# A change to a kernel

A Trainium2 kernel in raw Bass. Each change is traced through the code before it is run; then its result is given, and at the end why.

## The inputs

From the reference program:

~~~python
D_MODEL = 1024
BATCH = 1
SEQ = 256
DEPTH = 2
GLA_HEADS = 4
GLA_VW = D_MODEL // 2
GLA_DV = GLA_VW // GLA_HEADS
GLA_KW = GLA_VW // 2
GLA_DK = GLA_KW // GLA_HEADS
GLA_LORA = 16
GLA_TAU = 16.0
GLA_CHUNK = 64
RWKV_W = D_MODEL - GLA_VW
RWKV_HEAD = 64
RWKV_HEADS = RWKV_W // RWKV_HEAD
RWKV_W_LORA = 32
RWKV_A_LORA = 32
RWKV_G_LORA = 96
RWKV_LNX_EPS = 64e-5
ATT_HEADS = 8
ATT_HEAD = D_MODEL // ATT_HEADS
IDX_HEADS = 8
IDX_DIM = 64
TOPK_MAX = 256
Q_BLOCK = 128
ROPE_THETA = 10000.0
NEG = -1e30
PEER_HEADS = 8
PEER_DKEY = 128
PEER_NKEYS = 128
PEER_N_EXPERTS = PEER_NKEYS * PEER_NKEYS
PEER_TOPK = 16
PEER_TOKEN_BLOCK = 128
DN_ALPHA = (2 * DEPTH) ** 0.25
DN_BETA = (8 * DEPTH) ** -0.25
LN_EPS = 1e-5
N_EVEN = (DEPTH + 1) // 2
N_ODD = DEPTH // 2
GLA_SPLITS = (GLA_KW, GLA_KW, GLA_VW, GLA_VW, GLA_LORA)
RWKV_SPLITS = (RWKV_W, RWKV_W, RWKV_W, RWKV_W_LORA, RWKV_A_LORA, RWKV_G_LORA)
GLA_IN = sum(GLA_SPLITS)
RWKV_IN = sum(RWKV_SPLITS)
F32 = jnp.float32
def setup_inputs(seed=0):
    out = dict(first_inputs(seed))
    for name, value in second_inputs(seed + 1).items():
        if name != "x":
            out[name + "_2"] = value
    return out
def setup_inputs(seed=0):
    import zlib
    import numpy as np
    out = dict(_drawn_inputs(seed))
    spreads = {}
    factors = {'gla_a_b': 3.246,
     'rwkv_w2': 8.0,
     'rwkv_lnx_b': 2.705,
     'norm_mix_g_2': 3.392,
     'conv_b_2': 11.827,
     'conv_ln_g_2': 18.013,
     'conv_ln_b_2': 16.28,
     'hgrn_onorm_g_2': 8.0,
     'norm_xa_g_2': 8.0,
     'norm_mem_g_2': 7.655,
     'router_group_b_2': 64.0,
     'router_expert_b_2': 43.904,
     'final_norm_g_2': 7.858,
     'norm_ffn_g_2': 8.0,
     'router_group_w_2': 3.857,
     'router_expert_w_2': 3.713,
     'moe_w_gate_2': 3.492,
     'moe_w_up_2': 3.306,
     'moe_w_down_2': 3.3}
    for name, (base, spread) in spreads.items():
        noise = np.random.default_rng([zlib.crc32(name.encode()), seed]).standard_normal(out[name].shape)
        drawn = base * np.exp(spread * noise) if base else spread * noise
        out[name] = jnp.asarray(drawn.astype(out[name].dtype))
    for name, factor in factors.items():
        out[name] = (out[name] * factor).astype(out[name].dtype)
    return out
~~~

## The kernel

This version passes the check below. Parts that the changes do not touch are left out, as marked.

~~~python
from contextlib import ExitStack
import numpy as np
import concourse.bass as bass
from concourse import mybir
ALU = mybir.AluOpType
ACT = mybir.ActivationFunctionType
AXX = mybir.AxisListType.X
F32 = mybir.dt.float32
U32 = mybir.dt.uint32
I32 = mybir.dt.int32
F32R = mybir.dt.float32r
P = 128
T = 256
TT = T // P
D = 1024
KD = D // P
# ... lines 17 to 23 left out
RMS_EPS = 1e-6
NEG = -1e30
TAKEN = -3e38
NKEYS = 128
# ... lines 28 to 32 left out
JC = 2
TG = 32
JG = 8
PEER_SLOTS = NKEYS // JC
# ... lines 37 to 56 left out
for _name, _n in [("gla_w2", 256), ("w2", 512), ("a2", 512), ("g2", 512), ("router", KD * 36)]:
# ... lines 58 to 62 left out
for _name, _n in [("ident", 128), ("iota", 128),
# ... lines 64 to 66 left out
                  ("causal", 512), ("ones", 128)]:
    CONST[_name] = (_at, _n)
# ... lines 69 to 75 stand in the diff
SEQ = {}
_n = 0
for _i, _name in enumerate(FIX):
    SEQ[_name] = _n
    _n += 1
SEQ["moe"] = _n
# ... lines 82 to 111 left out
def two_blocks(nc, x, mem, consts, cols, rows, small, subk, wfix, peer, moe, gtab, ctab, kvtab, out):
# ... lines 113 to 128 left out
    arena = nc.alloc_sbuf_tensor("arena", [P, 23800], F32)
# ... lines 130 to 133 left out
    def A(off, *shape):
        n = 1
        for d in shape:
            n *= d
        v = arena[:, off:off + n]
        if len(shape) == 2:
            return v.rearrange("p (a b) -> p a b", a=shape[0])
        if len(shape) == 3:
            return v.rearrange("p (a b c) -> p a b c", a=shape[0], b=shape[1])
        return v
# ... lines 144 to 156 left out
    def bank(b, *shape):
        v = ps[:, b, :]
        n = 1
        for d in shape:
            n *= d
        v = v[:, 0:n] if shape else v
        if len(shape) == 2:
            return v.rearrange("p (a b) -> p a b", a=shape[0])
        if len(shape) == 3:
            return v.rearrange("p (a b c) -> p a b c", a=shape[0], b=shape[1])
        return v
# ... lines 168 to 176 left out
    def S(name):
        if name not in sems:
            sems[name] = nc.alloc_semaphore(name)
        return sems[name]
    full = [S(f"slot{s}_loaded") for s in range(NSLOT)]
    used = {"gqk": ("ein_mm", 2), "gsm": ("ein_mm", 4), "gv": ("ein_mm", 6), "gg": ("ein_mm", 8),
            "rr": ("ein_mm", 10), "rk": ("ein_mm", 12), "rv": ("ein_mm", 14),
            "eo0": ("eo_mm", 1), "eo1": ("eo_mm", 2),
            "oqi": ("odd_tensor", 1), "okv": ("odd_tensor", 2), "oq0": ("odd_tensor", 3), "oq1": ("odd_tensor", 4),
            "oo0": ("odd_tensor", 14), "oo1": ("odd_tensor", 15),
            "co": ("yc_mm", 1), "ho": ("yr_mm", 2), "mo0": ("mo_mm", 1), "mo1": ("mo_mm", 2),
            "xq0": ("xa_mm", 2), "xq1": ("xa_mm", 4), "xk0": ("memory_mm", 6), "xk1": ("memory_mm", 8),
            "xv0": ("memory_mm", 10), "xv1": ("memory_mm", 12), "xo0": ("xo_mm", 1), "xo1": ("xo_mm", 2)}
    for n, name in enumerate(["w2a", "w2g", "w2q", "w2f", "w2i", "w2gr", "w2gc0", "w2gc1", "w2gq0", "w2gq1"]):
        used[name] = ("in2_mm", 2 * n + 2)
# ... lines 192 to 198 stand in the diff
        ["xt0", "ct0", "xtp0", "xto", "oqt", "xtp1", "xt1", "mt", "xxt", "xft"])}
    EVEN_ACT = {step: n + 1 for n, step in enumerate(
        ["act_gz", "act_gz2", "gla_l", "gla_exp", "rw_small", "rw_sig", "rw_sig2", "rw_g", "rw_nrm", "rw_exp"])}
    EVEN_DVE = {step: n + 1 for n, step in enumerate(
        ["gla_z", "gla_b", "gla_qk", "rw_mix", "gla_state", "rw_free", "rw_sq", "rw_L", "rw_sq2", "rw_rk", "rw_tilde"])}
    ODD_PE = {"oin_mm": 1, "oi_mm": 5, "os_mm": 6, "ol_mm": 8, "opt_mm": 10, "oo_mm": 11, "oout_mm": 14}
# ... lines 205 to 211 stand in the diff
        ins.then_inc(S("dve_step"), 1)
        nc.vector.wait_ge(S("dve_step"), dve_steps[0])
    def pe_transpose_tokens(pe, src, use):
        for tt in range(TT):
# ... lines 216 to 220 left out
    def take_transposed(dve, dst, use, gain=None):
        for tt in range(TT):
            for q in range(2):
                g = 2 * tt + q
                dve.wait_ge(S("rows_turned"), ROWS_T[use] + g + 1)
                if gain is None:
                    dve.tensor_copy(dst[:, 4 * q:4 * q + 4, tt * P:(tt + 1) * P], bank(g, 4, P)).then_inc(S("rows_taken"), 1)
# ... lines 228 to 232 left out
    def pe_channels(pe, w, c0, n, rhs, b, o, kd=KD):
        for k in range(kd):
            last = pe.matmul(ps[0:n, b, o:o + T], w[:, k, c0:c0 + n], rhs[:, k, :], start=(k == 0), stop=(k == kd - 1))
        return last
    def pe_tokens(pe, w, c0, n, lhs, tt, b, kd=KD):
        for k in range(kd):
            last = pe.matmul(ps[:, b, 0:n], lhs[:, k, tt * P:(tt + 1) * P], w[:, k, c0:c0 + n],
                             start=(k == 0), stop=(k == kd - 1))
        return last
    def slot(name, cols_, kd=KD):
        return ring[:, SEQ[name] % NSLOT, 0:kd * cols_].rearrange("p (k n) -> p k n", k=kd)
    def layer_norm_rows(dve, key, n_parts, src, width, eps, tmp):
# ... lines 245 to 248 left out
        dve.tensor_scalar(tmp[:, :, 14:15], tmp[:, :, 13:14], eps, None, ALU.add).then_inc(S("variance"), 1)
        dve.wait_ge(S("deviation"), NORM[key])
# ... lines 251 to 253 left out
    def std_on_scalar(act, key, v):
        act.wait_ge(S("variance"), NORM[key])
        act.activation(v, v, ACT.Sqrt).then_inc(S("deviation"), 1)
    def dve_rms(dve, key, src, width, rs, tmp, dst):
        link(dve.tensor_tensor(tmp, src, src, ALU.mult))
        link(dve.tensor_reduce(rs, tmp, AXX, ALU.add))
        dve.tensor_scalar(rs, rs, 1.0 / width, RMS_EPS, ALU.mult, ALU.add).then_inc(S("variance"), 1)
        dve.wait_ge(S("deviation"), NORM[key])
        link(dve.reciprocal(rs, rs))
        return dve.tensor_tensor(dst, src, along(rs, width), ALU.mult)
# ... lines 264 to 312 left out
    def load_ln_rows(pool, name, free, count):
        pool.wait_ge(free, count)
        o = ROWS[name + "_g"][0]
        pool.dma_start(lnrow[:, :, :].rearrange("p a d -> p (a d)"),
                       rows[0:1, o:o + 2 * D].to_broadcast([P, 2 * D])).then_inc(S("lnrow_in"), 16)
# ... lines 318 to 321 left out
    def even_tensor(pe):
# ... lines 323 to 334 left out
        def pair_of_tiles(name):
            chunk_wait(pe, SEQ[name])
# ... lines 337 to 341 left out
        def two_token_tiles(name):
            chunk_wait(pe, SEQ[name])
            for tt in range(TT):
                pe_tokens(pe, slot(name, 512), 0, 512, xT, tt, turn()).then_inc(mm, 1)
        pair_of_tiles("gqk")
        chunk_wait(pe, SEQ["gsm"])
# ... lines 348 to 350 left out
        pe_channels(pe, w, 16, 32, xT, b, T).then_inc(mm, 1)
        b = turn()
        pe_channels(pe, w, 48, 32, xT, b, 0)
        pe_channels(pe, w, 80, 96, xT, b, T).then_inc(mm, 1)
# ... lines 355 to 364 left out
        for tt in range(TT):
# ... lines 366 to 387 left out
        for tt in range(TT):
# ... lines 389 to 411 left out
        for tt in range(TT):
# ... lines 413 to 416 left out
        for tt in range(TT):
# ... lines 418 to 430 left out
        for tt in range(TT):
# ... lines 432 to 533 left out
        for tt in range(TT):
# ... lines 535 to 547 left out
        for h in range(2):
            name = f"eo{h}"
            chunk_wait(pe, SEQ[name])
# ... lines 551 to 553 left out
    def even_scalar(act):
        mm, ev = S("ein_mm"), S("ein_ev")
        act.wait_ge(mm, 1)
        act.copy(gqT, bank(0, 2, T)).then_inc(ev, 1)
        act.wait_ge(mm, 2)
        act.copy(gkT, bank(1, 2, T)).then_inc(ev, 1)
# ... lines 560 to 562 left out
        act.copy(rsm[0:32, 0, 1:T + 1], ps[0:32, 2, T:2 * T]).then_inc(ev, 1)
        act.wait_ge(mm, 4)
        act.copy(rsm[0:32, 1, 1:T + 1], ps[0:32, 3, 0:T])
        act.copy(rsm[0:96, 2, 1:T + 1], ps[0:96, 3, T:2 * T]).then_inc(ev, 1)
# ... lines 567 to 572 left out
        for g in range(4, 6):
            act.wait_ge(mm, g + 1)
            act.copy(gv[:, g - 4, :], bank(g % 4)).then_inc(ev, 1)
# ... lines 576 to 583 left out
        for g in range(8, 14):
            act.wait_ge(mm, g + 1)
            n, h = (g - 8) // 2, g % 2
            act.copy(raw[n][:, 2 * h:2 * h + 2, 1:T + 1], bank(g % 4, 2, T)).then_inc(ev, 1)
# ... lines 588 to 600 left out
        for tt in range(TT):
# ... lines 602 to 611 left out
        act.wait_ge(S("variance"), NORM["gla"])
        act.activation(ms, ms, ACT.Sqrt).then_inc(S("deviation"), 1)
        mm, ea = S("rw_mm"), S("rw_ea")
        for i in range(4):
# ... lines 616 to 625 left out
            act.copy(vtok[:, :, i * P:(i + 1) * P], bank(1, 4, P)[:, 2:4]).then_inc(ea, 1)
# ... lines 627 to 642 left out
        act.wait_ge(S("variance"), NORM["lnx"])
        act.activation(lst[:, 1, :], lst[:, 1, :], ACT.Sqrt).then_inc(std, 1)
        std_on_scalar(act, "ln0", lnst[:, :, 14:15])
    def even_vector(dve):
# ... lines 647 to 675 left out
        def mix(n):
            name, dst = (("mu_r", r_), ("mu_k", k_), ("mu_v", v_))[n]
# ... lines 678 to 689 left out
        dve.sem_inc(S("even_vector"), 1)
# ... lines 691 to 703 left out
        dve.sem_inc(S("even_vector"), 1)
        mix(1)
        mix(2)
        for tt in range(TT):
# ... lines 708 to 710 left out
        dve.sem_inc(S("even_vector"), 1)
# ... lines 712 to 756 left out
        dve.tensor_scalar(ms, ms, 1.0 / P, LN_EPS, ALU.mult, ALU.add).then_inc(S("variance"), 1)
        dve.wait_ge(S("deviation"), NORM["gla"])
# ... lines 759 to 844 left out
        for tt in range(TT):
# ... lines 846 to 854 left out
        dve.tensor_scalar(lst[:, 1, :], lst[:, 1, :], 1.0 / 64, LNX_EPS, ALU.mult, ALU.add).then_inc(S("variance"), 1)
        v16 = vtok.rearrange("p a (h e) -> p (a h) e", e=64)
        link(dve.tensor_tensor(ysq.rearrange("p a (h e) -> p (a h) e", e=64), v16, along(bonus, 64), ALU.mult))
        dve.wait_ge(S("deviation"), NORM["lnx"])
# ... lines 859 to 875 left out
        dve.sem_inc(S("x_ready"), 1)
# ... lines 877 to 893 left out
    coef_hi, coef_lo = ([AR(o + 512 * m, JC, T) for o in (16384, 8192)] for m in range(2))
    v_hi, v_lo = ([AR(o + 1024 * m, D) for o in (14336, 10240, 12288, 17408)] for m in range(2))
    u_hi, u_lo = ([AR(o + 1024 * m, KD, P) for o in (8192, 17408)] +
# ... lines 897 to 927 stand in the diff
                for k in range(4):
# ... lines 929 to 962 stand in the diff
    h_stored = [S(f"h_stored{q}") for q in range(2)]
    block_in = [S(f"block{q}_loaded") for q in range(2)]
    def three_passes(pe, dst, lhs, rhs, start, stop, **kw):
        (lh, ll), (rh, rl_) = lhs, rhs
        pe.matmul(dst, lh, rh, start=start, stop=False, **kw)
        pe.matmul(dst, lh, rl_, start=False, stop=False, **kw)
        return pe.matmul(dst, ll, rh, start=False, stop=stop, **kw)
# ... lines 970 to 980 left out
    def peer_tensor(pe, l):
        pe.wait_ge(S("x_ready"), 2 * l + 1)
# ... lines 983 to 985 left out
        for name in (f"pq{l}0", f"pq{l}1"):
            chunk_wait(pe, SEQ[name])
            for h in range(2):
                for i in range(2):
                    last = pe_channels(pe, slot(name, 512), (2 * h + i) * P, P, xT, 4 + g, i * T)
# ... lines 991 to 994 left out
        for tt in range(TT):
            for c in range(2):
                q = slice(64 * c, 64 * c + 64)
                for h4 in range(2):
                    for h in range(4):
                        last = pe.matmul(ps[:, 4 * tt + 2 * c + h4, h * P:(h + 1) * P],
# ... lines 1001 to 1008 stand in the diff
                pe.wait_ge(S("h_gelu"), hb + c - 1)
            for j in range(JC):
                m = JC * (hb + c) + j
                pe.wait_ge(S("w1_lo"), m + 1)
                for k in range(KD):
                    last = three_passes(pe, ps[:, c % 2, j * T:(j + 1) * T],
                                        (u_hi[m % NB][:, k, :], u_lo[m % NB][:, k, :]),
                                        (xT_hi[:, k, :], xT_lo[:, k, :]), k == 0, k == KD - 1)
                last.then_inc(S("h_mm"), 1)
# ... lines 1018 to 1034 left out
        def experts_y(c):
            pe.wait_ge(S("coef"), hb + c + 1)
            for j in range(JC):
                m = JC * (hb + c) + j
                pe.wait_ge(S("w2_lo"), m + 1)
                for tt in range(TT):
                    q = slice(tt * P, (tt + 1) * P)
                    for h in range(2):
                        d = slice(512 * h, 512 * h + 512)
                        last = three_passes(pe, bank(4 + 2 * tt + h), (coef_hi[c % 2][:, j, q], coef_lo[c % 2][:, j, q]),
                                            (v_hi[m % NB][:, d], v_lo[m % NB][:, d]),
                                            c == 0 and j == 0, c == PEER_SLOTS - 1 and j == JC - 1)
                last.then_inc(S("y_mm"), 1)
        pe.wait_ge(S("psc_ev"), 8 * l + 8)
# ... lines 1049 to 1080 stand in the diff
                act.wait_ge(*u_loaded(l, c))
            if c >= 2:
                act.wait_ge(S("h_mm"), m - NB + 1)
            act.copy(u_hi[m % NB], u_raw(c, j)).then_inc(S("w1_hi"), 1)
        def gelu(c):
            q = c // BLOCK
            act.wait_ge(S("h_mm"), JC * (hb + c + 1))
            if c % BLOCK == 0 and q >= 2:
                act.wait_ge(h_stored[q % 2], 16 * (8 * l + q // 2))
            at = c % BLOCK * JC
            act.activation(h_out[q % 2][:, at:at + JC, :], bank(c % 2, JC, T), ACT.Gelu).then_inc(S("h_gelu"), 1)
            if c % BLOCK == BLOCK - 1:
                act.wait_ge(S("h_gelu"), hb + c + 1)
# ... lines 1094 to 1106 left out
        def split_v(c, j):
# ... lines 1108 to 1110 left out
            if c == 1:
                act.wait_ge(S("h_mm"), JC * (hb + PEER_SLOTS))
            if c >= 2:
                act.wait_ge(S("y_mm"), m - NB + 1)
            act.copy(v_hi[m % NB], v_raw(c, j)).then_inc(S("w2_hi"), 1)
        def round_coef(c):
            act.wait_ge(S("coef_full"), hb + c + 1)
            if c == 1:
                act.wait_ge(S("h_mm"), JC * (hb + PEER_SLOTS))
            if c >= 2:
                act.wait_ge(S("y_mm"), JC * (hb + c - 1))
            at = c % BLOCK * JC
            act.copy(coef_hi[c % 2], h_in[c // BLOCK % 2][:, at:at + JC, :]).then_inc(S("coef_hi"), 1)
        for c in range(2):
            for j in range(JC):
                split_u(c, j)
        for c in range(PEER_SLOTS):
            if c + 2 < PEER_SLOTS:
                split_u(c + 2, 0)
            if c == PEER_SLOTS - 1:
                split_v(0, 0)
                round_coef(0)
                split_v(0, 1)
# ... lines 1134 to 1157 stand in the diff
            for j in range(JC):
                m = JC * (hb + done) + j
                dve.wait_ge(S("w1_hi"), m + 1)
                dve.tensor_tensor(u_lo[m % NB], u_raw(done, j), u_hi[m % NB].bitcast(F32), ALU.subtract)\
                   .then_inc(S("w1_lo"), 1)
            done += 1
# ... lines 1164 to 1170 stand in the diff
            for r in range(2):
                q = slice(8 * r, 8 * r + 8)
# ... lines 1173 to 1179 left out
                if r == 0:
                    link(last)
                    for i in range(n):
# ... lines 1183 to 1203 stand in the diff
            w = slice(8 * tt, 8 * tt + 8)
            dve.wait_ge(S("sums"), TT * l + tt + 1)
# ... lines 1206 to 1211 left out
        known = done
# ... lines 1213 to 1221 left out
        for n in range(4):
            dve.wait_ge(S("key_picked"), 4 * l + n + 1)
            link(dve.tensor_reduce((slotI, slotJ)[n % 2][:, n // 2, :], oneh[n % 2], AXX, ALU.add))
# ... lines 1225 to 1237 stand in the diff
        dve.tensor_copy(GT, ps[:, 7, 0:T]).then_inc(S("slots_ready"), 1)
        dve.wait_ge(S("slots_ready"), 2 * l + 2)
        def one_hots(g):
            u, t8 = g % 2, slice(8 * g, 8 * g + 8)
            if g >= 2:
                dve.wait_ge(S("g_mm"), gb + g - 1)
# ... lines 1244 to 1250 stand in the diff
        while done < PEER_SLOTS:
            residue_u()
        def product(c):
# ... lines 1254 to 1256 left out
            at = c % BLOCK * JC
            h_ = h_in[b % 2][:, at:at + JC, :].rearrange("p j (c t) -> p j c t", t=TG)
            dve.tensor_tensor(h_, h_, g_in[b % 2][:, :, at:at + JC, :].rearrange("p c j t -> p j c t"), ALU.mult)\
               .then_inc(S("coef_full"), 1)
        def residue_v(c, j):
            m = JC * (hb + c) + j
            dve.wait_ge(S("w2_hi"), m + 1)
            dve.tensor_tensor(v_lo[m % NB], v_raw(c, j), v_hi[m % NB].bitcast(F32), ALU.subtract).then_inc(S("w2_lo"), 1)
        def residue_coef(c):
            at = c % BLOCK * JC
            dve.wait_ge(S("coef_hi"), hb + c + 1)
            dve.tensor_tensor(coef_lo[c % 2], h_in[c // BLOCK % 2][:, at:at + JC, :], coef_hi[c % 2].bitcast(F32),
                              ALU.subtract).then_inc(S("coef"), 1)
        for c in range(PEER_SLOTS):
            product(c)
# ... lines 1272 to 1277 stand in the diff
                xs = xtok[:, tt, 512 * h:512 * h + 512]
                last = dve.scalar_tensor_tensor(xs, xs, ALPHA, bank(4 + 2 * tt + h), ALU.mult, ALU.add)
        link(last)
        layer_norm_rows(dve, f"lnf{l}", TT, lambda i: xtok[:, i, :], D, LN_EPS, lnst2)
# ... lines 1282 to 1284 left out
        dve.sem_inc(S("x_ready"), 1)
    def load_peer(sp, l):
        hb, gb = PEER_SLOTS * l, GROUPS * l
        def load_u(c):
            if c >= 4:
                sp.wait_ge(S("w1_lo"), JC * (hb + c - 3))
# ... lines 1291 to 1295 left out
        def load_v(c):
            if c >= 8:
                sp.wait_ge(S("w2_lo"), JC * (hb + c - 7))
            elif c < 4:
                sp.wait_ge(S("w1_lo"), JC * (hb + PEER_SLOTS - 4 + c + 1))
# ... lines 1301 to 1303 left out
            else:
                sp.wait_ge(S("h_mm"), JC * (hb + PEER_SLOTS))
# ... lines 1306 to 1334 left out
        for tt in range(TT):
# ... lines 1336 to 1351 left out
    q_raw, qi_raw, kv_raw = A(0, TT, D), A(2048, TT, 512), A(3072, TT, 328)
    q_rot, rotA, rotB = A(3776, TT, D), A(5824, D), A(6848, D)
    qT, qi_rot, qiT = A(7872, 8, T), A(9920, TT, 512), A(10944, 4, T)
    k_rot, kT, ki_rot, kiT = A(11968, TT, P), A(12224, T), A(12480, TT, P), A(12736, T)
# ... lines 1356 to 1365 stand in the diff
        pe.wait_ge(S("rows_taken"), ROWS_T["xto"] + 4)
        for n, (name, w) in enumerate((("oqi", 512), ("okv", 328), ("oq0", 512), ("oq1", 512))):
            chunk_wait(pe, SEQ[name])
            for tt in range(TT):
                last = pe_tokens(pe, slot(name, w), 0, w, xT, tt, 2 * ((n + 2) % 4) + tt)
            last.then_inc(S("odd_tensor"), 1)
        pe.wait_ge(S("odd_vector"), ODD_DVE["oi_rot"])
        for tt in range(TT):
# ... lines 1374 to 1380 left out
        last.then_inc(S("odd_tensor"), 1)
        pe.wait_ge(S("odd_vector"), ODD_DVE["oi_ev"])
        pe.wait_ge(S("odd_scalar"), ODD_ACT["oin_ev"] + 3)
        for tt in range(TT):
# ... lines 1385 to 1388 left out
                                     qiT[q, i, tt * P:(tt + 1) * P], kiT[q, :], start=True, stop=True)
            last.then_inc(S("odd_tensor"), 1)
# ... lines 1391 to 1409 stand in the diff
                for st in range(tt + 1):
# ... lines 1411 to 1423 stand in the diff
            act.wait_ge(S("odd_tensor"), ODD_PE["oin_mm"] + n)
            for tt in range(TT):
                last = act.copy(dst[:, tt, :], ps[:, b + tt, 0:w])
            last.then_inc(S("odd_scalar"), 1)
        for tt in range(TT):
            act.wait_ge(S("odd_tensor"), ODD_PE["os_mm"] + tt)
# ... lines 1430 to 1438 stand in the diff
        def rotate(dst, src, n, half, cs, sn, dup=1):
            a = rotA[:, 0:2 * n * half].rearrange("p (h e) -> p h e", e=half)
# ... lines 1441 to 1444 left out
            for r in range(dup):
                d = dst[:, r * 2 * n * half:(r + 1) * 2 * n * half].rearrange("p (h e) -> p h e", e=half)
# ... lines 1447 to 1450 left out
        for tt in range(TT):
# ... lines 1452 to 1454 left out
        dve.sem_inc(S("odd_vector"), 1)
        link(dve.tensor_scalar(wis, kv_raw[:, :, 320:328], 8 ** -0.5 * 64 ** -0.5, None, ALU.mult))
        link(dve.tensor_scalar(negm, K("causal", TT, T), -1.0, -NEG, ALU.add, ALU.mult))
        dve.wait_ge(S("odd_tensor"), ODD_PE["oi_mm"])
# ... lines 1459 to 1461 left out
        dve.tensor_copy(kiT, ps[:, 6, T:2 * T]).then_inc(S("odd_vector"), 1)
        dve.wait_ge(S("odd_scalar"), ODD_ACT["oin_ev"] + 3)
        for tt in range(TT):
            rotate(q_rot[:, tt, :], q_raw[:, tt, :], 8, 64, cosa[:, tt, :], sina[:, tt, :])
        dve.sem_inc(S("odd_vector"), 1)
# ... lines 1467 to 1479 left out
        for r in range(NSEL // 8):
            for tt in range(TT):
                last = dve.max(m8[:, tt, :], score[:, tt, :])
            link(last)
            for tt in range(TT):
                last = dve.match_replace(score[:, tt, :], m8[:, tt, :], score[:, tt, :], TAKEN)
            link(last)
# ... lines 1487 to 1493 stand in the diff
                last = dve.scalar_tensor_tensor(logit[:, 2 * b:2 * b + 2, :], bank(4 * tt + b, 2, T), P ** -0.5,
                                                over(selm[:, tt, :], 1, 2), ALU.mult, ALU.add)
            link(last)
            link(dve.tensor_reduce(hmax, logit, AXX, ALU.max))
            dve.tensor_tensor(logit, logit, along(hmax, T), ALU.subtract).then_inc(S("odd_vector"), 1)
            dve.wait_ge(S("odd_scalar"), ODD_ACT["oexp"] + tt)
            link(dve.tensor_reduce(hsum, logit, AXX, ALU.add))
            link(dve.reciprocal(hsum, hsum))
            dve.tensor_tensor(logit, logit, along(hsum, T), ALU.mult).then_inc(S("odd_vector"), 1)
            dve.wait_ge(S("odd_tensor"), ODD_PE["opt_mm"] + 2 * tt)
            for st in range(tt + 1):
                for h4 in range(2):
                    last = dve.tensor_copy(pT[:, st, h4 * 512:(h4 + 1) * 512], bank(2 * st + h4))
            last.then_inc(S("odd_vector"), 1)
            dve.wait_ge(S("odd_tensor"), ODD_PE["oo_mm"] + 2 * tt)
# ... lines 1509 to 1511 left out
            last.then_inc(S("odd_vector"), 1)
        for h in range(2):
            dve.wait_ge(S("odd_tensor"), ODD_PE["oout_mm"] + h)
# ... lines 1515 to 1522 left out
        dve.sem_inc(S("x_ready"), 1)
# ... lines 1524 to 1554 left out
    def mix2_tensor(pe):
        pe.wait_ge(S("n1"), 1)
# ... lines 1557 to 1567 left out
        for name in IN2:
# ... lines 1569 to 1573 left out
            chunk_wait(pe, SEQ[name])
# ... lines 1575 to 1598 left out
        for tt in range(TT):
# ... lines 1600 to 1604 left out
        for tt in range(TT):
# ... lines 1606 to 1618 left out
        for tt in range(TT):
# ... lines 1620 to 1628 left out
        chunk_wait(pe, SEQ["co"])
        for tt in range(TT):
# ... lines 1631 to 1634 left out
        for tt in range(TT):
# ... lines 1636 to 1639 left out
        chunk_wait(pe, SEQ["ho"])
        for tt in range(TT):
# ... lines 1642 to 1647 left out
        for h in range(2):
            chunk_wait(pe, SEQ[f"mo{h}"])
# ... lines 1650 to 1652 left out
    def mix2_scalar(act):
        act.wait_ge(S("variance"), NORM["n1"])
        act.activation(rs2[:, 0, :], rs2[:, 0, :], ACT.Sqrt).then_inc(S("deviation"), 1)
# ... lines 1656 to 1661 left out
        for name in IN2:
            dst, fn = dsts[name]
            for h in range(2):
# ... lines 1665 to 1681 left out
                act.activation(o, i_, fn).then_inc(S("in2_ev"), 1)
# ... lines 1683 to 1693 left out
        act.wait_ge(S("variance"), NORM["ho"])
        act.activation(ms2, ms2, ACT.Sqrt).then_inc(S("deviation"), 1)
# ... lines 1696 to 1704 left out
    def mix2_vector(dve):
# ... lines 1706 to 1708 left out
        dve.sem_inc(S("lb_in"), 1)
# ... lines 1710 to 1712 left out
        dve.sem_inc(S("n1"), 1)
# ... lines 1714 to 1763 left out
        for tt in range(TT):
# ... lines 1765 to 1771 left out
        dve.sem_inc(S("cv"), 1)
        dve.wait_ge(S("cv_mm"), 2)
        for tt in range(TT):
# ... lines 1775 to 1799 left out
        for tt in range(TT):
# ... lines 1801 to 1809 left out
        for tt in range(TT):
# ... lines 1811 to 1823 left out
        dve.sem_inc(S("merged"), 1)
        take_transposed(dve, mT, "mt")
        add_to_x(dve, S("mo_mm"))
        dve.sem_inc(S("x_ready"), 1)
    def add_to_x(dve, done, counts=(1, 2)):
        for h in range(2):
            dve.wait_ge(done, counts[h])
# ... lines 1831 to 1839 left out
    def load_memory_kv(pool):
        pool.wait_ge(S("kv_stored"), 32)
        pool.wait_ge(S("x_ready"), 5)
        pool.dma_start(kxT, kvtab[0].rearrange("p (k t) -> p k t", k=KD)).then_inc(S("kv_in"), 16)
        pool.dma_start(vx, kvtab[1].rearrange("p (a d) -> p a d", a=TT)).then_inc(S("kv_in"), 16)
    def xa_tensor(pe):
        pe.wait_ge(S("nx"), 1)
# ... lines 1847 to 1850 left out
        for name in ("xq0", "xq1"):
            chunk_wait(pe, SEQ[name])
# ... lines 1853 to 1859 left out
        for tt in range(TT):
# ... lines 1861 to 1867 left out
        for tt in range(TT):
# ... lines 1869 to 1881 left out
        for h in range(2):
            chunk_wait(pe, SEQ[f"xo{h}"])
# ... lines 1884 to 1886 left out
    def xa_scalar(act):
        act.wait_ge(S("variance"), NORM["nx"])
        act.activation(rsx, rsx, ACT.Sqrt).then_inc(S("deviation"), 1)
        for g in range(4):
            act.wait_ge(S("xa_mm"), g + 1)
            act.copy(qxT[:, 2 * g:2 * g + 2, :], bank(4 + g, 2, T)).then_inc(S("xa_ev"), 1)
        act.wait_ge(S("xs"), 1)
        act.activation(sx, sx, ACT.Exp).then_inc(S("xexp"), 1)
    def xa_vector(dve):
        link(dve_rms(dve, "nx", xtok[:, :, :], D, rsx, sqx, xn[:, :, :]))
        dve.sem_inc(S("nx"), 1)
# ... lines 1898 to 1909 left out
        for tt in range(TT):
# ... lines 1911 to 1918 left out
        dve.sem_inc(S("x_ready"), 1)
# ... lines 1920 to 1935 left out
    cnt, upto, before, over_, nth = (A(R_AT + 456 + 32 * n, 32) for n in range(5))
# ... lines 1937 to 1977 left out
    def moe_tensor(pe):
        pe.wait_ge(S("nf"), 1)
        pe_transpose_tokens(pe, xn, "xft")
        pe.wait_ge(S("rows_taken"), ROWS_T["xft"] + 4)
        for tt in range(TT):
# ... lines 1983 to 2044 left out
    def moe_scalar(act):
        act.wait_ge(S("variance"), NORM["nf"])
        act.activation(rsm2[:, 0, :], rsm2[:, 0, :], ACT.Sqrt).then_inc(S("deviation"), 1)
        def split_hi(m):
# ... lines 2049 to 2053 left out
            act.copy(w_hi[m % NUNIT], unit_raw(m)).then_inc(S("mo_hi"), 1)
        def window_hi(b):
# ... lines 2056 to 2058 left out
            act.copy(x_hi_b, xs_hi[:, :, bass.ds(at, WINDOW)].bitcast(F32)).then_inc(S("mo_x_hi"), 1)
        act.wait_ge(S("nf"), 1)
        act.copy(xn_hi, xn[:, :, :]).then_inc(S("xn_hi"), 1)
# ... lines 2062 to 2071 left out
        act.wait_ge(S("xs_lo"), KD)
# ... lines 2073 to 2082 left out
        def hidden_hi(b):
# ... lines 2084 to 2086 left out
            act.copy(h_hi, bank(4)).then_inc(S("mo_h_hi"), 1)
        def take_rows(b):
# ... lines 2089 to 2091 left out
            act.copy(m_out, ps[:, 6:8, :].rearrange("p b n -> p (b n)")).then_inc(S("mo_out"), 1)
# ... lines 2093 to 2116 left out
        act.wait_ge(S("variance"), NORM["fn"])
        act.activation(rsm2[:, 1, :], rsm2[:, 1, :], ACT.Sqrt).then_inc(S("deviation"), 1)
    def moe_vector(dve):
        link(dve_rms(dve, "nf", xtok[:, :, :], D, rsm2[:, 0, :], sqm, xn[:, :, :]))
        dve.sem_inc(S("nf"), 1)
# ... lines 2122 to 2149 left out
        for tt in range(TT):
            last = dve.max(v8[:, tt, :], ing[:, tt, :])
        link(last)
        for tt in range(TT):
# ... lines 2154 to 2177 left out
        for tt in range(TT):
            last = dve.tensor_scalar(to_sorted[:, tt, :], iota512, pos[0][:, tt:tt + 1], None, ALU.is_equal)
        link(last)
        for tt in range(TT):
# ... lines 2182 to 2204 left out
        dve.wait_ge(S("xs_lo"), KD)
# ... lines 2206 to 2262 left out
        dve.sem_inc(S("out_ready"), 1)
    def moe_pool(pool):
        pool.wait_ge(S("x_ready"), 6)
# ... lines 2266 to 2269 left out
        pool.dma_start(lnrow[:, 0, :], rows[0:1, o:o + D].to_broadcast([P, D])).then_inc(S("fin_in"), 16)
# ... lines 2271 to 2277 left out
    def load_moe(sp):
# ... lines 2279 to 2282 left out
        def weights(kind, b):
            at = ("gate", "up", "down").index(kind)
            if b < NEXP:
                return moe[3 * b + at]
            return moe[bass.ds(spare[b - NEXP] * 3 + at, 1)].rearrange("a p s -> (a p) s")
# ... lines 2288 to 2305 left out
    def load_fixed(sp, first, last):
        for n in range(first, last):
            peer_done = [l for l in range(2) if 0 <= n - after_peer[l] < NSLOT]
            for l in peer_done:
                sp.wait_ge(S("w2_lo"), JC * (PEER_SLOTS * l + PEER_SLOTS - 6 + 2 * (n - after_peer[l])))
# ... lines 2311 to 2316 left out
    with block_ctx as block:
        @block.sync
        def _(sp):
            load_fixed(sp, 0, after_peer[0])
            load_peer(sp, 0)
            load_fixed(sp, after_peer[0], after_peer[1])
            load_peer(sp, 1)
            load_fixed(sp, after_peer[1], SEQ["moe"])
# ... lines 2325 to 2327 left out
        def _(pool):
            even_clear(pool)
            load_sub_keys(pool, 0)
            load_ln_rows(pool, "mix0", S("cat_ready"), 1)
            load_ln_rows(pool, "ffn0", S("x_ready"), 1)
# ... lines 2333 to 2341 stand in the diff
            mix2_pool(pool)
            load_memory_kv(pool)
# ... lines 2344 to 2372 left out
def kernel(**inputs):
# ... lines 2374 to 2443 left out
    kvtab = nc.dram_tensor("memory_keys_values", (2, P, KD * T), F32).ap()
# ... lines 2445 to 2448 left out
~~~

## The check

Each version is built for the chip and then run in the instruction-level simulator with its race detector on. The run must end, and the outputs must be finite and agree with the reference within bounds. A version can fail by a data race, a semaphore race, a deadlock, NaN or inf, wrong values, a read of memory that it has not written, or a refusal by the build. The simulator fills memory that was never written with NaN and refuses most reads of bytes that still belong to an earlier tile.

## Change 1, to the kernel above

~~~diff
--- before.py
+++ after.py
@@ -69,7 +69,7 @@
     _at += _n
 NCONST = _at
 FIX = ["gqk", "gsm", "gv", "gg", "rr", "rk", "rv", "eo0", "eo1", "pq00", "pq01",
-       "oqi", "okv", "oq0", "oq1", "oo0", "oo1", "pq10", "pq11", "xk0", "xk1", "xv0", "xv1",
+       "oqi", "okv", "oq0", "oq1", "xk0", "xk1", "xv0", "xv1", "oo0", "oo1", "pq10", "pq11",
        "w2a", "w2g", "w2q", "w2f", "w2i", "w2gr", "w2gc0", "w2gc1", "w2gq0", "w2gq1",
        "co", "ho", "mo0", "mo1", "xq0", "xq1", "xo0", "xo1"]
 SMALL_CHUNK = {"gsm": KD * 176, "okv": KD * 328}
@@ -192,7 +192,7 @@
     for l in range(2):
         used |= {f"pq{l}0": ("pq_mm", 4 * l + 2), f"pq{l}1": ("pq_mm", 4 * l + 4)}
     at_seq = {n: name for name, n in SEQ.items() if name in FIX}
-    before_peer, after_peer = (SEQ["pq01"], SEQ["xv1"]), (SEQ["oqi"], SEQ["w2a"])
+    before_peer, after_peer = (SEQ["pq01"], SEQ["pq11"]), (SEQ["oqi"], SEQ["w2a"])
     def chunk_wait(pe, n):
         pe.wait_ge(full[n % NSLOT], 16 * (n // NSLOT + 1))
     ROWS_T = {use: 4 * n for n, use in enumerate(
@@ -205,7 +205,7 @@
     ODD_ACT = {"oin_ev": 1, "os_ev": 5, "oexp": 7}
     ODD_DVE = {"oi_rot": 1, "oi_ev": 2, "oq_rot": 3, "olog": 4, "op": 5, "opt_ev": 6, "oo_ev": 7}
     NORM = {key: n + 1 for n, key in enumerate(
-        ["gla", "lnx", "ln0", "lnf0", "ln1", "nm", "lnf1", "n1", "lnc", "ho", "nx", "nf", "fn"])}
+        ["gla", "lnx", "ln0", "nm", "lnf0", "ln1", "lnf1", "n1", "lnc", "ho", "nx", "nf", "fn"])}
     dve_steps = [0]
     def link(ins):
         dve_steps[0] += 1
@@ -897,31 +897,31 @@
                   [ring_r[:, o + 1024 * m:o + 1024 * m + 1024].rearrange("p (k e) -> p k e", k=KD)
                    for o in (2 * SLOT, 2 * SLOT + 2048)] for m in range(2))
     xT_hi, xT_lo = AR(19456, KD, T), AR(21504, KD, T)
-    memtok, memT, kv_out = A(17152, TT, D), A(19456, KD, T), A(21504, 2048)
-    rsm_m = A(23680, TT)
-    def memory_tensor(pe):
-        pe.wait_ge(S("psc_ev"), 16)
+    memtok, memT, kv_out = A(21504, TT, D), A(19456, KD, T), A(21504, 2048)
+    mem_sq, rsm_m = A(9216, D), A(23712, TT)
+    def memory_turned(pe):
         pe.wait_ge(S("mem_normed"), 1)
+        pe.wait_ge(S("h_gelu"), PEER_SLOTS)
         for tt in range(TT):
             for q in range(2):
                 for k in range(4):
                     c = (4 * q + k) * P
                     last = pe.transpose(ps[:, 2 * tt + q, k * P:(k + 1) * P], memtok[:, tt, c:c + P], ident)
                 last.then_inc(S("memory_mm"), 1)
-        pe.wait_ge(S("memory_ev"), 4)
-        g = 0
-        for name in ("xk0", "xk1", "xv0", "xv1"):
+    def memory_group(pe, g):
+        name, h = ("xk0", "xk1", "xv0", "xv1")[g // 2], g % 2
+        b = 5 if g == 7 else 4 + g % 4
+        if h == 0:
             chunk_wait(pe, SEQ[name])
-            for h in range(2):
-                if name[1] == "v":
-                    last = pe_tokens(pe, slot(name, 512), 0, 512, memT, h, g)
-                else:
-                    for i in range(2):
-                        last = pe_channels(pe, slot(name, 512), (2 * h + i) * P, P, memT, g, i * T)
-                last.then_inc(S("memory_mm"), 1)
-                g += 1
-        pe.wait_ge(S("memory_ev"), 12)
-    def memory_scalar(act):
+        if g >= 4:
+            pe.wait_ge(S("memory_ev"), 4 + g - 3)
+        if name[1] == "v":
+            last = pe_tokens(pe, slot(name, 512), 0, 512, memT, h, b)
+        else:
+            for i in range(2):
+                last = pe_channels(pe, slot(name, 512), (2 * h + i) * P, P, memT, b, i * T)
+        last.then_inc(S("memory_mm"), 1)
+    def memory_taken(act):
         for tt in range(TT):
             for q in range(2):
                 act.wait_ge(S("memory_mm"), 2 * tt + q + 1)
@@ -929,34 +929,43 @@
                     last = act.activation(memT[:, 4 * q + k, tt * P:(tt + 1) * P], ps[:, 2 * tt + q, k * P:(k + 1) * P],
                                           ACT.Copy, scale=col("g_mem", 4 * q + k))
                 last.then_inc(S("memory_ev"), 1)
-        for g in range(8):
-            act.wait_ge(S("memory_mm"), 4 + g + 1)
-            if g < 4:
-                dst = kv_out[:, 512 * g:512 * g + 512]
-            else:
-                dst = kv_out.rearrange("p (a d) -> p a d", a=TT)[:, g % 2, 512 * (g // 2 - 2):512 * (g // 2 - 1)]
-            if g == 4:
-                act.wait_ge(S("kv_stored"), 16)
-            act.copy(dst, bank(g)).then_inc(S("memory_ev"), 1)
-            if g % 4 == 3:
-                act.wait_ge(S("memory_ev"), 4 + g + 1)
-                act.dma_start(kvtab[g // 4], kv_out).then_inc(S("kv_stored"), 16)
+    def take_memory_group(act, g):
+        b = 5 if g == 7 else 4 + g % 4
+        act.wait_ge(S("memory_mm"), 4 + g + 1)
+        if g < 4:
+            dst = kv_out[:, 512 * g:512 * g + 512]
+        else:
+            dst = kv_out.rearrange("p (a d) -> p a d", a=TT)[:, g % 2, 512 * (g // 2 - 2):512 * (g // 2 - 1)]
+        if g == 4:
+            act.wait_ge(S("kv_stored"), 16)
+        act.copy(dst, bank(b)).then_inc(S("memory_ev"), 1)
+        if g % 4 == 3:
+            act.wait_ge(S("memory_ev"), 4 + g + 1)
+            act.dma_start(kvtab[g // 4], kv_out).then_inc(S("kv_stored"), 16)
     def memory_vector(dve):
         dve.wait_ge(S("mem_in"), 16)
-        link(dve_rms(dve, "nm", memtok, D, rsm_m, A(4096, TT, D), memtok))
-        dve.sem_inc(S("mem_normed"), 1)
+        for tt in range(TT):
+            link(dve.tensor_tensor(mem_sq, memtok[:, tt, :], memtok[:, tt, :], ALU.mult))
+            link(dve.tensor_reduce(rsm_m[:, tt:tt + 1], mem_sq, AXX, ALU.add))
+        dve.tensor_scalar(rsm_m, rsm_m, 1.0 / D, RMS_EPS, ALU.mult, ALU.add).then_inc(S("variance"), 1)
+    def memory_scaled(dve):
+        dve.wait_ge(S("deviation"), NORM["nm"])
+        link(dve.reciprocal(rsm_m, rsm_m))
+        for tt in range(TT):
+            last = dve.tensor_scalar(memtok[:, tt, :], memtok[:, tt, :], rsm_m[:, tt:tt + 1], None, ALU.mult)
+        last.then_inc(S("mem_normed"), 1)
     def load_memory(pool):
-        pool.wait_ge(S("x_ready"), 3)
+        pool.wait_ge(S("h_mm"), JC * PEER_SLOTS)
         pool.dma_start(memtok, mem.rearrange("(a p) d -> p a d", p=P)).then_inc(S("mem_in"), 16)
     lnst2 = A(23680, TT, 16)
     GROUPS = T // 8
     SHARE = TG // 8
     BLOCK = JG // JC
     NB = 4
-    EXP_AT, SLOTS_AT, GATES_FROM = (23, 13), (28, 17), (30, 19)
-    GATES_TO = 60
-    def groups_at(l, c):
-        first, many = GATES_FROM[l], GATES_TO - GATES_FROM[l]
+    EXP_AT, SLOTS_AT, GATES_FROM, GATES_TO = 23, 28, 30, 60
+    MEMORY_AT = 20
+    def groups_at(c):
+        first, many = GATES_FROM, GATES_TO - GATES_FROM
         return [g for g in range(GROUPS) if first + g * many // GROUPS == c]
     half_full = [S(f"half{h}_loaded") for h in range(2 * NSLOT)]
     g_stored = [S(f"g_stored{q}") for q in range(2)]
@@ -1001,8 +1010,6 @@
                                          qTp[q, 4 * h4 + h, tt * P:(tt + 1) * P], skT[q, 4 * h4 + h, :],
                                          start=True, stop=True)
                     last.then_inc(S("psc_mm"), 1)
-        if l == 1:
-            memory_tensor(pe)
         hb, gb = PEER_SLOTS * l, GROUPS * l
         def experts_h(c):
             if c >= 2:
@@ -1049,32 +1056,28 @@
         pe.wait_ge(S("x_split"), l + 1)
         for c in range(PEER_SLOTS):
             experts_h(c)
-            if c == SLOTS_AT[l]:
+            if c == SLOTS_AT:
                 turn_slots()
-            for g in groups_at(l, c):
+            for g in groups_at(c):
                 gates(g)
         pe.wait_ge(S("g_ev"), gb + GROUPS)
         for c in range(PEER_SLOTS):
             experts_y(c)
+            if l == 0 and c == MEMORY_AT + 20:
+                memory_turned(pe)
     def peer_scalar(act, l):
         hb, gb = PEER_SLOTS * l, GROUPS * l
         def round_x():
             act.wait_ge(S("rows_taken"), ROWS_T[f"xtp{l}"] + 4)
             act.copy(xT_hi, xT[:, :, :]).then_inc(S("x_hi"), 1)
-        if l == 0:
-            round_x()
+        round_x()
         for g in range(4):
             act.wait_ge(S("pq_mm"), 4 * l + g + 1)
             act.copy(qTp[:, 2 * g:2 * g + 2, :], bank(4 + g, 2, T)).then_inc(S("pq_ev"), 1)
-        if l == 1:
-            std_on_scalar(act, "nm", rsm_m)
         for b in range(8):
             tt, c, h4 = b // 4, b // 2 % 2, b % 2
             act.wait_ge(S("psc_mm"), 8 * l + b + 1)
             act.copy(s_sb[:, tt, 8 * c + 4 * h4:8 * c + 4 * h4 + 4, :], bank(b, 4, P)).then_inc(S("psc_ev"), 1)
-        if l == 1:
-            memory_scalar(act)
-            round_x()
         def split_u(c, j):
             m = JC * (hb + c) + j
             if j == 0:
@@ -1134,24 +1137,26 @@
             gelu(c)
             if c + 2 < PEER_SLOTS:
                 split_u(c + 2, 1)
-            if c == EXP_AT[l]:
+            if c == EXP_AT:
                 act.wait_ge(S("gate_in"), l + 1)
                 act.activation(bv, bv, ACT.Exp).then_inc(S("gate_exp"), 1)
-            for g in groups_at(l, c):
+            for g in groups_at(c):
                 take_gates(g)
         for c in range(1, PEER_SLOTS):
             split_v(c, 0)
             round_coef(c)
             split_v(c, 1)
+            if l == 0 and c == MEMORY_AT + 5:
+                std_on_scalar(act, "nm", rsm_m)
+            if l == 0 and c == MEMORY_AT + 22:
+                memory_taken(act)
         std_on_scalar(act, f"lnf{l}", lnst2[:, :, 14:15])
     def peer_vector(dve, l):
         hb, gb = PEER_SLOTS * l, GROUPS * l
         take_transposed(dve, xT, f"xtp{l}")
-        done, spent, paced = 0, 0, False
+        done, spent = 0, 0
         def split_x():
             dve.wait_ge(S("x_hi"), l + 1)
-            if l == 1:
-                dve.wait_ge(S("kv_stored"), 32)
             dve.tensor_tensor(xT_lo, xT[:, :, :], xT_hi.bitcast(F32), ALU.subtract).then_inc(S("x_split"), 1)
         def residue_u():
             nonlocal done
@@ -1164,7 +1169,7 @@
         def between(work):
             nonlocal spent
             spent += work
-            if paced and spent >= 24:
+            if spent >= 24:
                 residue_u()
                 spent = 0
         def top16(src, vals, idx, n, work):
@@ -1183,21 +1188,12 @@
                         last = dve.match_replace(src(i), vals[:, i, q], src(i), TAKEN)
                         between(work)
                 link(last)
-        if l == 1:
-            memory_vector(dve)
-        else:
-            split_x()
-            paced = True
+        split_x()
         for tt in range(TT):
             dve.wait_ge(S("psc_ev"), 8 * l + 4 * tt + 4)
             w = slice(16 * tt, 16 * tt + 16)
             top16(lambda i: s_sb[:, tt, i, :], tv[:, w], ti[:, w], 16, 2)
             dve.sem_inc(S("keys_best"), 1)
-        if l == 1:
-            split_x()
-            paced = True
-            residue_u()
-            residue_u()
         link(dve.tensor_copy(tif, ti))
         between(6)
         for tt in range(TT):
@@ -1225,13 +1221,13 @@
             between(16)
             if n < 2:
                 mark(n + 2)
-        assert known - 1 <= EXP_AT[l] <= done, (known, done)
+        assert known - 1 <= EXP_AT <= done, (known, done)
         dve.wait_ge(S("gate_exp"), l + 1)
         link(dve.tensor_reduce(gsum, bv, AXX, ALU.add))
         link(dve.reciprocal(gsum, gsum))
         dve.tensor_tensor(slotG.rearrange("p a (h k) -> p (a h) k", h=8), bv, along(gsum, TOPK), ALU.mult)\
            .then_inc(S("slots_ready"), 1)
-        assert done - 2 <= SLOTS_AT[l] <= done, done
+        assert done - 2 <= SLOTS_AT <= done, done
         residue_u()
         dve.wait_ge(S("slots_mm"), l + 1)
         dve.tensor_copy(arena[:, 16384:16896], bank(6))
@@ -1244,7 +1240,7 @@
             dve.tensor_tensor(ohJ[u], over(K("iota"), 1, 8), along(JT[:, t8], P), ALU.is_equal).then_inc(S("g_j"), 1)
             dve.tensor_tensor(ohI[u], over(K("iota"), 1, 8), along(IT[:, t8], P), ALU.is_equal).then_inc(S("g_onehot"), 1)
         for c in range(PEER_SLOTS):
-            for g in groups_at(l, c):
+            for g in groups_at(c):
                 while done < min(c + 2, PEER_SLOTS):
                     residue_u()
                 one_hots(g)
@@ -1272,6 +1268,10 @@
             residue_v(c, 0)
             residue_coef(c)
             residue_v(c, 1)
+            if l == 0 and c == MEMORY_AT:
+                memory_vector(dve)
+            if l == 0 and c == MEMORY_AT + 10:
+                memory_scaled(dve)
         dve.wait_ge(S("y_mm"), JC * PEER_SLOTS * (l + 1))
         for tt in range(TT):
             for h in range(2):
@@ -1356,10 +1356,10 @@
     wis = A(12992, TT, 8)
     relu_s = A(13008, TT * 8, T)
     score, selm, negm = A(17104, TT, T), A(17616, TT, T), A(18128, TT, T)
-    logit, pT = A(18640, 8, T), A(20688, 2, 8 * P)
-    m8, hmax, hsum = A(22736, TT, 8), A(22752, 8), A(22760, 8)
+    logit, pT = A(3776, 8, T), A(5824, 2, 8 * P)
+    m8, hmax, hsum = A(18640, TT, 8), A(18656, 8), A(18664, 8)
     oT = A(0, 8, T)
-    lnst3 = A(22800, TT, 16)
+    lnst3 = A(18672, TT, 16)
     def odd_tensor(pe):
         pe.wait_ge(S("x_ready"), 2)
         pe_transpose_tokens(pe, xtok, "xto")
@@ -1391,19 +1391,22 @@
         pe.wait_ge(S("odd_scalar"), ODD_ACT["os_ev"] + 1)
         pe.wait_ge(S("odd_vector"), ODD_DVE["oq_rot"])
         pe_transpose_tokens(pe, q_rot, "oqt")
+        for g in range(4):
+            memory_group(pe, g)
         pe.wait_ge(S("rows_taken"), ROWS_T["oqt"] + 4)
-        for tt in range(TT):
+        def logits(tt):
             for h in range(8):
                 last = pe.matmul(ps[:, 4 * tt + h // 2, (h % 2) * T:(h % 2 + 1) * T], qT[:, h, tt * P:(tt + 1) * P], kT,
                                  start=True, stop=True)
             last.then_inc(S("odd_tensor"), 1)
-        for tt in range(TT):
+        def turn_weights(tt):
             pe.wait_ge(S("odd_vector"), ODD_DVE["op"] + 4 * tt)
             for st in range(tt + 1):
                 for h in range(8):
                     last = pe.transpose(ps[:, 2 * st + h // 4, (h % 4) * P:(h % 4 + 1) * P],
                                         logit[:, h, st * P:(st + 1) * P], ident)
             last.then_inc(S("odd_tensor"), 1)
+        def attend(tt):
             pe.wait_ge(S("odd_vector"), ODD_DVE["opt_ev"] + 4 * tt)
             for h4 in range(2):
                 b = (2, 3)[h4] if tt == 0 else h4
@@ -1411,13 +1414,27 @@
                     last = pe.matmul(ps[:, b, :], kv_raw[:, st, P:2 * P], pT[:, st, h4 * 512:(h4 + 1) * 512],
                                      start=(st == 0), stop=(st == tt))
             last.then_inc(S("odd_tensor"), 1)
-        pe.wait_ge(S("odd_vector"), ODD_DVE["oo_ev"] + 4)
-        for h in range(2):
-            name = f"oo{h}"
-            chunk_wait(pe, SEQ[name])
-            for tt in range(TT):
-                last = pe_tokens(pe, slot(name, 512), 0, 512, oT, tt, 4 + 2 * h + tt)
-            last.then_inc(S("odd_tensor"), 1)
+        def project(tt):
+            pe.wait_ge(S("odd_vector"), ODD_DVE["oo_ev"] + 4 * tt)
+            for h in range(2):
+                chunk_wait(pe, SEQ[f"oo{h}"])
+                last = pe_tokens(pe, slot(f"oo{h}", 512), 0, 512, oT, tt, 4 + 2 * h + tt)
+                if tt == 1:
+                    last.then_inc(S("odd_tensor"), 1)
+        logits(0)
+        for g in range(4, 7):
+            memory_group(pe, g)
+        pe.wait_ge(S("memory_ev"), 4 + 7)
+        logits(1)
+        turn_weights(0)
+        attend(0)
+        pe.wait_ge(S("odd_vector"), ODD_DVE["olog"] + 4)
+        project(0)
+        memory_group(pe, 7)
+        turn_weights(1)
+        attend(1)
+        pe.wait_ge(S("memory_ev"), 4 + 8)
+        project(1)
     def odd_scalar(act):
         for n, (dst, b, w) in enumerate(((qi_raw, 4, 512), (kv_raw, 6, 328), (q_raw[:, :, 0:512], 0, 512),
                                          (q_raw[:, :, 512:1024], 2, 512))):
@@ -1430,9 +1447,16 @@
             for b in range(4):
                 last = act.activation(relu_s[:, 8 * tt + 2 * b:8 * tt + 2 * b + 2, :], bank(4 * tt + b, 2, T), ACT.Relu)
             last.then_inc(S("odd_scalar"), 1)
-        for tt in range(TT):
+        def weights(tt):
             act.wait_ge(S("odd_vector"), ODD_DVE["olog"] + 4 * tt)
             act.activation(logit, logit, ACT.Exp).then_inc(S("odd_scalar"), 1)
+        for g in range(5):
+            take_memory_group(act, g)
+        weights(0)
+        take_memory_group(act, 5)
+        take_memory_group(act, 6)
+        weights(1)
+        take_memory_group(act, 7)
         std_on_scalar(act, "ln1", lnst3[:, :, 14:15])
     def odd_vector(dve):
         take_transposed(dve, xT, "xto")
@@ -1487,7 +1511,7 @@
         link(dve.scalar_tensor_tensor(selm, score, TAKEN / 2, K("causal", TT, T), ALU.is_le, ALU.mult))
         link(dve.tensor_scalar(selm, selm, -1.0, -NEG, ALU.add, ALU.mult))
         for tt in range(TT):
-            dve.wait_ge(S("odd_tensor"), ODD_PE["ol_mm"] + 1)
+            dve.wait_ge(S("odd_tensor"), ODD_PE["ol_mm"] + tt)
             if tt > 0:
                 dve.wait_ge(S("odd_tensor"), ODD_PE["opt_mm"] + 2 * (tt - 1))
             for b in range(4):
@@ -2333,9 +2357,9 @@
             select_pool(pool, 0)
             gate_one_hots(pool, 0)
             load_sub_keys(pool, 1)
+            load_memory(pool)
             load_ln_rows(pool, "mix1", S("x_ready"), 2)
             load_ln_rows(pool, "ffn1", S("x_ready"), 3)
-            load_memory(pool)
             select_pool(pool, 1)
             gate_one_hots(pool, 1)
             load_second(pool)
~~~

### Trace

1. The diff, hunk by hunk.
   - `FIX`: xk0..xv1 move before oo0, oo1, pq10, pq11; this touches ring slots. `before_peer[1]` becomes pq11.
   - `NORM`: nm moves to 4, lnf0 to 5, ln1 to 6.
   - `memtok` moves to 21504; new `mem_sq` at 9216; `rsm_m` at 23712. The memory work is split into `memory_turned`, `memory_group`, `memory_taken`, `take_memory_group`, `memory_vector` and `memory_scaled`. `load_memory` waits on `h_mm`.
   - `EXP_AT` and its siblings become scalars. Peer 0 takes the memory hooks; peer 1 loses its memory calls, and `split_x` loses `kv_stored >= 32`.
   - Odd layer: `logit`, `pT`, `m8`, `hmax`, `hsum`, `lnst3` move; the PE and ACT sequences interleave with memory groups; the DVE logits wait becomes `ol_mm + tt`.
   - Pool: `load_memory` is issued earlier.

2. Ring order. The indices are oqi 11, okv 12, oq0 13, oq1 14, xk0 15, xk1 16, xv0 17, xv1 18, oo0 19, oo1 20, pq10 21, pq11 22, w2a 23. `before_peer[1]` is 22 and `after_peer[1]` is 23, the same numbers as before. `NSLOT` is not printed; the peer wait `PEER_SLOTS - 6 + 2 * (n - after_peer[l])` reaches 64 at offset 3, which suggests 4. With 4 slots, oo0 reuses xk0's slot after `memory_mm` 6 (group 1), oo1 after 8, pq10 after 10, pq11 after 12 (group 7). Groups 0 to 3 precede `project(0)` on PE, so oo0 and oo1 can arrive. No cycle is found.

3. Norm counters. In peer 0 DVE raises variance for nm at c=20 and for lnf0 after the loop; ACT takes nm at c=25 and lnf0 at the end. That matches 4 then 5, and ln0 = 3 lies before the peer layer.

4. Could peer 0 deadlock? DVE c=20 needs `mem_in`, and the pool issues it after `h_mm >= 128`, which is reached before the y phase. ACT c=25 needs variance 4 from DVE c=20; DVE c=30 needs deviation 4 from ACT c=25. PE after y(40) needs `mem_normed` from DVE c=30. ACT c=42 needs `memory_mm` 1..4, issued after y(40); its own `y_mm` wait for c=42 covers only y(40). This chain closes. The waits inside `load_sub_keys(pool, 1)` are left out.

5. Peer 0 bytes. `memtok` occupies 21504..23552, which is `xT_lo`; PE reads it only in `experts_h`, finished at `h_mm` 128. `memT` at 19456..21504 is `xT_hi`, equally finished. `mem_sq` 9216..10240 lies between `coef` (8192..9216) and the v buffers (from 10240); the u halves there are dead after `h_mm` 128. `rsm_m` starts where `lnst2` ends, 23680+32 = 23712. `h_in` and `g_in` addresses are not printed. PE turns into banks 0..3 after `h_gelu` 64 and `g_ev`, while y sits in banks 4..7.

6. DVE chain within memory. Each product and reduce carries `link`, and so does the reciprocal, so the scalar pointer `rsm_m` is waited for before use. The two final `tensor_scalar` writes are disjoint, and the second one raises `mem_normed`.

7. Odd-layer banks. Groups 0..3 use banks 4..7 after `os_ev + 1`; `logits(0)` uses 0..3 after `rows_taken`. Group 4 (bank 4) waits `memory_ev` 5, group 5 waits 6, group 6 (bank 6) waits 7, each the drain of its bank's earlier holder. `logits(1)` waits 11. `project(0)` writes banks 4 and 6 after `olog + 4` = 8, when DVE has read the second logits. Group 7 writes bank 5. `turn_weights(1)` writes 0..3 after `op + 4` = 9, past `oo_ev` 7. `project(1)` writes banks 5 and 7 after `memory_ev` 12. No bank clash.

8. Odd-layer counts. `odd_tensor` goes 8, 9 (logits), 10, 11, 12, 13, then 14 and 15 only for tt=1 of `project`, matching `oout_mm` and `used`. ACT runs groups 0..4, `weights(0)`, 5, 6, `weights(1)`, 7. PE's wait for 11 needs `weights(0)`, which needs DVE `olog` 4, which now needs only `odd_tensor` 8. `weights(1)` needs `olog + 4`, after `logits(1)` and turning at 10. That order holds.

9. Odd-layer bytes. `logit` 3776..5824 overlays `q_rot`, whose PE transposes precede `logits(0)`. `pT` 5824..7872 overlays `rotA`/`rotB` and ends at `qT`. `m8` begins at 18640, where `negm` ends; `lnst3` ends at 18704. `memT` and `kv_out`, from 19456 upward, are clear of all of these.

10. First reuse of `kv_out`. `if g == 4: act.wait_ge(S("kv_stored"), 16)` orders the second fill after the first store. At g=7 ACT issues `act.dma_start(kvtab[1], kv_out).then_inc(S("kv_stored"), 16)`, then goes on to `std_on_scalar(act, "ln1", ...)` without waiting. Who waits for 32 before 21504..23552 is written again?

11. The next writer is DVE's `split_x` in peer 1: `dve.tensor_tensor(xT_lo, ...)`, with `xT_lo = AR(21504, KD, T)`, exactly `kv_out`'s bytes. Its only printed wait is `x_hi >= 2`. The removed lines were `if l == 1: dve.wait_ge(S("kv_stored"), 32)`. `x_hi` comes from an ACT copy behind `rows_taken`; none of that waits for the DMA. ACT's queue order covers issue only, and the Trainium skill's DMA page says a DMA's data is known complete only at its full semaphore count.

12. Might an unprinted line supply that wait? Unchanged lines before `split_x(1)` cannot wait for `kv_stored` 32, since the earlier version produced that count inside peer 1's own ACT sequence, and such a wait would have hung it. The changed lines hold only the wait for 16. The remaining printed wait, `pool.wait_ge(S("kv_stored"), 32)` in `load_memory_kv`, is followed by `x_ready >= 5`, well after peer 1, on another queue. The DMA read of `kv_out` and the DVE write of `xT_lo` are therefore unordered on every schedule.

13. Weighing. Ring, counters, banks and the moved odd-layer buffers close. The store of the second half of keys and values against peer 1's `xT_lo` has no ordering edge. In time the store likely ends first, so values could be right, but a race detector judges the missing edge. The forecast is a data race in SBUF.

Verdict before the run: it fails with a data race (chance of passing: 8 in 100).

### Result

The version failed with a data race.

~~~text
RaceCondition: Single-core race (core 0)
WRITE(rounded_52) without proper synchronization with prior op READ(arena) that updates kv_stored to 32, but this WRITE only waited on kv_stored >= 16. The prior op is SDMA packets on HWDGE queue of Activation (qActDynamicHW) engines 0,1,2,3,4,5,6,7,8,9,10,11,12,13,14,15 (#30 on engine 0).
Prior Instruction I-2785 : ACT DMACopy wait:S[memory_ev]>=12 out=[dt.float32@memory_keys_values_set+262144:[[2048, 128], [1, 2048]]] in=[dt.float32@arena_set+21504:[[23800, 128], [1, 2048]]] queue=qActDynamicHW mode=Copy oob_is_err=True cce_op=AluOpType.bypass single_packet=False ant_dge_precooked=True  update:S[kv_stored]+=16
Current Instruction I-24087 : DVE TensorTensor wait:S[x_hi]>=2 out=[dt.float32r@rounded_52_set+21504:[[23800, 128], [1, 2048]]] in=[dt.float32@xT_set:[[2048, 128], [1, 2048]], dt.float32@rounded_52_set+19456:[[23800, 128], [1, 2048]]] op=AluOpType.subtract  update:S[x_split]++1
~~~

## Trying a fix

Steps 10 to 12 found this fault. I-2785 is the ACT store of kv_out at 21504, which takes kv_stored to 32; I-24087 is split_x in peer 1, covered only to 16. Its deleted wait for 32 must return where split_x now stands.

~~~diff
--- before.py
+++ after.py
@@ -1158,4 +1158,6 @@
         def split_x():
             dve.wait_ge(S("x_hi"), l + 1)
+            if l == 1:
+                dve.wait_ge(S("kv_stored"), 32)
             dve.tensor_tensor(xT_lo, xT[:, :, :], xT_hi.bitcast(F32), ALU.subtract).then_inc(S("x_split"), 1)
         def residue_u():
~~~

The full count orders both stores before DVE overwrites 21504..23552. ACT issues the second store in odd_scalar, before std_on_scalar for ln1, and that store needs nothing from peer 1, so the new wait closes no cycle. The memT bytes that round_x overwrites were last read before memory_mm 12, which ACT waited for. The remaining risk is a second fault in the moved buffers or in left-out peer 1 lines, which the race hid. Chance of passing: 85 in 100.

The patched version passed the check.

The run confirms that the restored wait removes the reported race and that no further fault shows in the simulator; the patched version was not run on a chip. The patch cures the fault. It gives up the overlap of the second store with `split_x` in peer 1 and with the DVE work behind it. A wait on ACT before the peer 1 copy in `round_x`, which raises `x_hi`, would also order the write, but would hold that copy back too.

## Why change 1 failed

The deciding rule comes from the DMA page of the Trainium skill: only the full semaphore count shows that a DMA's data has landed. Before the change, the two deleted lines in `split_x` supplied that count. On a chip a late store would put `xT_lo` bytes into `kvtab[1]`, the memory values. A projection, a norm and transposes lie between, so the store likely ends first, but nothing guarantees it.

The trace in hindsight. The forecast of a data race was right, and steps 10 to 12 decided it. Recounted and holding: `h_mm` 128 in steps 4 and 5, `memory_ev` 12 and `olog + 4` = 8 in step 7, `odd_tensor` 8 to 15 in step 8, and `lnst3` ending at 18704 in step 9. Step 2 infers 4 ring slots from the peer wait, step 4 leaves `load_sub_keys` open, and step 5 has no `h_in` or `g_in` addresses. The patched version differs from the failing one only in the restored wait, so its pass settles those doubts for the simulator. Step 12 argued about unprinted lines, and the message bears it out. Step 13 named no second fault, and none appeared.

To carry over. When work is moved out of a phase and its waits are deleted with it, list every DMA that still reads the shared bytes and find the wait for its full count before their next writer. A wait for an earlier store from the same buffer does not cover the last one.
